# A change to a kernel

A Trainium2 kernel in raw Bass. Each change is traced through the code before it is run; then its result is given, and at the end why.

## The inputs

From the reference program:

~~~python
D_MODEL = 1024
BATCH = 1
SEQ = 256
DEPTH = 2
N_EVEN = (DEPTH + 1) // 2
N_ODD = DEPTH // 2
D_HYENA = D_MODEL // 2
HYENA_ORDER = 2
SHORT_CONV = 3
FILTER_EMB = 33
FILTER_ORDER = 64
DECAY_FAST_PCT = 0.3
DECAY_SLOW_PCT = 1.5
DECAY_TARGET = 1e-2
HEAD_DIM = 64
N_Q_HEADS = (D_MODEL - D_HYENA) // HEAD_DIM
N_KV_HEADS = 2
WINDOW = 128
BLOCK = 128
D_IN0 = (HYENA_ORDER + 1) * D_HYENA + (N_Q_HEADS + 2 * N_KV_HEADS) * HEAD_DIM
RWKV_HEAD = 64
RWKV_HEADS = D_MODEL // RWKV_HEAD
LORA_W = 64
LORA_A = 64
LORA_G = 160
GN_EPS = 64e-5
D_FF = 2816
NORM_EPS = 1e-6
kernel_name = 'hybrid_hyena_swa_rwkv7_macaron_encoder'
~~~

The reference program's inputs, by name, type and shape:

~~~text
x: float32 [1, 256, 1024]
ffn1_norm: float32 [2, 1024]
ffn1_wg: float32 [2, 1024, 2816]
ffn1_wu: float32 [2, 1024, 2816]
ffn1_wd: float32 [2, 2816, 1024]
mix_norm: float32 [2, 1024]
ffn2_norm: float32 [2, 1024]
ffn2_wg: float32 [2, 1024, 2816]
ffn2_wu: float32 [2, 1024, 2816]
ffn2_wd: float32 [2, 2816, 1024]
ab_w_in: float32 [1, 1024, 2304]
ab_conv_w: float32 [1, 3, 1536]
ab_conv_b: float32 [1, 1536]
hy_f1_w: float32 [1, 33, 64]
hy_f1_b: float32 [1, 64]
hy_f2_w: float32 [1, 64, 64]
hy_f2_b: float32 [1, 64]
hy_f3_w: float32 [1, 64, 64]
hy_f3_b: float32 [1, 64]
hy_f4_w: float32 [1, 64, 1024]
hy_sin_freq: float32 [1, 64]
hy_bias: float32 [1, 512]
attn_q_norm: float32 [1, 64]
attn_k_norm: float32 [1, 64]
attn_sink: float32 [1, 8]
ab_w_out: float32 [1, 1024, 1024]
rw_mu: float32 [1, 6, 1024]
rw_w_r: float32 [1, 1024, 1024]
rw_w_k: float32 [1, 1024, 1024]
rw_w_v: float32 [1, 1024, 1024]
rw_w_o: float32 [1, 1024, 1024]
rw_w0: float32 [1, 2, 1024]
rw_w1: float32 [1, 2, 1024, 64]
rw_w2: float32 [1, 2, 64, 1024]
rw_a0: float32 [1, 2, 1024]
rw_a1: float32 [1, 2, 1024, 64]
rw_a2: float32 [1, 2, 64, 1024]
rw_g1: float32 [1, 1024, 160]
rw_g2: float32 [1, 160, 1024]
rw_k_k: float32 [1, 1024]
rw_k_a: float32 [1, 1024]
rw_r_k: float32 [1, 16, 64]
rw_ln_w: float32 [1, 1024]
rw_ln_b: float32 [1, 1024]
~~~

## The kernel

This version passes the check below. Parts that the changes do not touch are left out, as marked.

~~~python
import math
from contextlib import ExitStack
import numpy as np
import concourse.bass as bass
from concourse import mybir
P = 128
C = 1024
L = 256
CT = C // P
F = 2816
FT = F // P
HT = 4
NQ, NKV, HD = 8, 2, 64
LORA_G = 160
CH = 64
NCH = L // CH
NU = 2 * NCH
# ... lines 18 to 52 left out
_cn = [("ones", P), ("ident", P), ("istack", CH), ("blockones", P), ("sel", CT * 16), ("selt", CT * P), ("perm", P),
       ("first", 2 * CH), ("first_incl", 2 * P), ("strict_incl", 2 * P), ("level", len(LEVELS) * 2 * CH), ("reset", L)]
# ... lines 55 to 69 left out
def build(nc, io):
# ... lines 71 to 77 left out
    with ctx:
# ... lines 79 to 87 left out
        raw = sb("raw", [P, 2, 3 * BLK])
# ... lines 89 to 105 left out
        bank = [gu_bank[:, i // 2, i % 2, :] for i in range(4)]
# ... lines 107 to 138 left out
        def parts(s):
            n = blocks_in(s) if isinstance(s, int) else 3
            return ((n - 1) * BLK, n * BLK) if n > 1 else (BLK // 2, BLK)
        def split_hi(act, s, slot=None, uses=None):
# ... lines 143 to 145 left out
            act.wait_ge(blocks_done, 3 * s - 3) if not (isinstance(s, int) and s < 2) else None
# ... lines 147 to 162 left out
        def pool_ffn(pool, s0):
# ... lines 164 to 166 left out
            elif s0 != S_FFN[1]:
# ... lines 168 to 184 left out
        def three(out_ap, lo_off, slot, xh, xl, start, stop, rows=slice(0, P), m=P, **kw):
# ... lines 186 to 208 left out
        def pe_down(pe, slot, b, par_, first, last=False):
# ... lines 210 to 390 left out
        def dve_ffn(dve, n, s0, q0, own):
# ... lines 392 to 394 left out
            both = rstd[:, :].rearrange("p (o t) -> p o t", o=1).broadcast_to([P, 2, L])
# ... lines 396 to 398 left out
            def rest(f, o):
                if isinstance(f, int) and f == 0:
                    dve.wait_ge(rstd_ready, n + 1)
                dve.wait_ge(gsum_ready, q0 + f + 1)
                nc.vector.tensor_tensor(gus[o], gus[o], both, ALU.mult).then_inc(gs_ready, 1)
# ... lines 404 to 644 left out
        def pe_mix0(pe):
# ... lines 646 to 650 left out
            def proj(j):
# ... lines 652 to 655 left out
                elif j > 4:
# ... lines 657 to 692 left out
            def scores(h):
# ... lines 694 to 699 left out
                r = slice(HD * (h % 2), HD * (h % 2) + HD)
# ... lines 701 to 713 left out
            def values(h):
# ... lines 715 to 717 left out
                elif h % 2 == 0:
                    pe.wait_ge(mix_hl, h // 2)
                kv, r = h // 4, slice(HD * (h % 2), HD * (h % 2) + HD)
# ... lines 721 to 738 left out
            for j in range(18):
# ... lines 740 to 742 left out
                elif j > 1:
# ... lines 744 to 806 left out
        def act_mix0(act):
# ... lines 808 to 830 left out
            for j in range(18):
# ... lines 832 to 859 left out
                elif m < 17:
# ... lines 861 to 872 left out
        def dve_mix0(dve, own):
            tt, stt, ts = nc.vector.tensor_tensor, nc.vector.scalar_tensor_tensor, nc.vector.tensor_scalar
# ... lines 875 to 884 left out
            def evacuate(j):
# ... lines 886 to 889 left out
                tt(u_home(j), u_home(j) if j < 3 else ub(j), rstd[:, :], ALU.mult).then_inc(u_ready, 1)
# ... lines 891 to 902 left out
            def norm():
                dve.wait_ge(bc_done, 1)
                for j in range(5):
# ... lines 906 to 908 left out
                    else:
                        own(ts(UQ[:, j, :], UQ[:, j, :], pcol("k_gain"), HD ** -0.5, ALU.mult, ALU.mult))
                        own.settle()
                        tt(KN[:, 0, :], UQ[:, j, :], half(BCAST[j], j), ALU.mult).then_inc(qn_ready, 1)
# ... lines 913 to 923 left out
            def shares(h):
                o = h % 2
                dve.wait_ge(ex_ready, h + 1)
                own(tt(aden, asum, aes, ALU.add))
# ... lines 928 to 933 left out
            def values(t):
                dve.wait_ge(mix_hh, t + 1)
                tt(AL[:, t, :], bank[2][:, 0:L], AH[:, t, :].bitcast(fp32), ALU.subtract).then_inc(mix_hl, 1)
            def times_filter(k):
                dve.wait_ge(zf_done, k + 1)
                for n in range(4):
                    i, o = ((0, 0), (1, 1), (0, 1), (1, 0))[n]
                    own(tt(TM[:, n, :], HRI[:, i, k, :], SPEC[k][o][:, :], ALU.mult))
                own.settle()
                own(tt(YRI[0][:, k, :], TM[:, 0, :], TM[:, 1, :], ALU.subtract))
                ins = tt(YRI[1][:, k, :], TM[:, 2, :], TM[:, 3, :], ALU.add)
# ... lines 945 to 974 left out
            for c in range(HT):
# ... lines 976 to 983 left out
                tt(y, y, UC[:, c, :], ALU.mult).then_inc(ym_ready, 1)
# ... lines 985 to 1017 left out
        def per_unit(n=NU, w=CH, pools=None):
            return splace(n * w, pools).rearrange("p (u s) -> p u s", s=w)
        def pair(n=NU, w=CH):
            return [per_unit(n, w), per_unit(n, w, fixed)]
        CE = splace(2 * L, front)
        AR = [per_unit(NU, 2 * CH, pools).rearrange("p u (i t) -> p u i t", i=2) for pools in (front, fixed)]
        BQ = pair(NU, 2 * CH)
        AQ, KTK, BTK = pair(), pair(), pair()
# ... lines 1026 to 1029 left out
        BB, KD = ([splace(2 * L, front), splace(2 * L, odd[2:])] for _ in range(2))
        TQ = splace(2 * NU * CH, odd[1:2]).rearrange("p (z i c s) -> p z i c s", z=2, i=2, c=NCH)
        ABD = splace(NU * CH, odd[2:]).rearrange("p (z c s) -> p z c s", z=2, c=NCH)
        zpools = [[scan3, 4 * L, 0]] + odd + fixed
        XL = [splace(NU * CH, odd[2:] if n < 3 else odd[1:2]).rearrange("p (z c s) -> p z c s", z=2, c=NCH)
              for n in range(len(LEVELS))]
        ZB = [splace(NU * CH, zpools).rearrange("p (z c s) -> p z c s", z=2, c=NCH) for _ in LEVELS[:-1]]
        ZB.append(splace(NU * CH // 2, zpools).rearrange("p (z c s) -> p z c s", z=2, c=NCH))
# ... lines 1038 to 1045 left out
        blockones, istack = ccols("blockones", P), ccols("istack", CH)
        def mask64(name, off):
            return ccols(name, CH, off).rearrange("p (o s) -> p o s", o=1).broadcast_to([P, NCH, CH])
        def mask(name, z):
            return ccols(name, P, z * P).rearrange("p (o s) -> p o s", o=1).broadcast_to([P, NCH, P])
        def by_unit(a):
            return a.rearrange("p (u t) -> p u t", t=CH)
# ... lines 1053 to 1055 left out
        k_read, rp_read, va_read, vd_read = sem("k_read"), sem("rp_read"), sem("va_read"), sem("vd_read")
# ... lines 1057 to 1064 left out
        tm_ready, rb_ready, bo_done, bo_read = sem("tm_ready"), sem("rb_ready"), sem("bo_done"), sem("bo_read")
        kd_ready, al_ready, be_ready, vc_ready = sem("kd_ready"), sem("al_ready"), sem("be_ready"), sem("vc_ready")
        tr_done, tr_ready, a_done, a_ready = sem("tr_done"), sem("tr_ready"), sem("a_done"), sem("a_ready")
        aq_done, aq_read, bq_done, abd_ready = sem("aq_done"), sem("aq_read"), sem("bq_done"), sem("abd_ready")
        xl_ready, z_done, zb_ready, d_done, t_ready = (sem(n) for n in "xl_ready z_done zb_ready d_done t_ready".split())
# ... lines 1070 to 1075 left out
        g_done, gt_ready, gn_n = sem("g_done"), sem("gt_ready"), sem("gn_n")
# ... lines 1077 to 1089 left out
        def pe_row_block(pe, slot, b, outs, i, k, wait=None):
# ... lines 1091 to 1105 left out
        def pe_lora_out(pe, slot, b, k):
            for m in range(4):
                for i in range(2):
                    for z in range(2):
# ... lines 1110 to 1113 left out
                        elif q == 4:
                            pe.wait_ge(hid_ready, 4)
                        elif q % 4 == 0:
                            pe.wait_ge(lr_ready, q - 4)
                        r = slice(64 * z, 64 * z + 64)
# ... lines 1119 to 1122 left out
        def pe_mix1(pe):
            pe_stats(pe, 4)
            for g, (name, k) in enumerate(MIX1_ORDER):
# ... lines 1126 to 1130 left out
                elif name == "r":
                    pe_row_block(pe, slot, b, RB4, CT + k, k)
                elif name == "v":
# ... lines 1134 to 1138 left out
                elif name == "l":
# ... lines 1140 to 1157 left out
            pe.wait_ge(va_read, 1)
# ... lines 1159 to 1165 left out
                pe_y(pe, CT - 1, 1, i)
                if i < 3:
                    pe_spread(pe, i + 2)
            pe_groupnorm(pe)
        def tiles(body):
            for t in range(CT):
                body(t, t % 2, t > 0, t < CT - 1)
        def units(i):
            return (i, 2 * NCH - 1 - i)
        def heads(dst, cols, w, x, start=True, stop=True):
            for h in range(2):
                r = slice(HD * h, HD * h + HD)
                last = nc.tensor.matmul(dst[r, cols], w[r], x[r], start=start, stop=stop)
            return last
        def both(p, u):
            return AR[p][:, u].rearrange("p i t -> p (i t)")
        def side(a, n, h):
            b = LEVELS[n]
            return a.rearrange("p (k h b) -> p k h b", h=2, b=b)[:, :, h, :]
        def late(z):
            return 1 - z
        def halves(h, cross):
            a, b = slice(HD * h, HD * h + HD), slice(HD * (1 - h), HD * (1 - h) + HD)
            return (a, b) if cross else (a, a)
        def crossed(dst, cols, w, x):
            for h in range(2):
                r, o = halves(h, True)
                last = nc.tensor.matmul(dst[o, cols], w[r], x[r], start=True, stop=True)
            return last
        def side_heads(dst, at, n, w, x, cross):
            for h in range(2):
                r, o = halves(h, cross)
                out_ = dst[o, at:at + CH // 2].rearrange("p (k b) -> p k b", b=LEVELS[n])
                last = nc.tensor.matmul(out_, w[r], x[r], start=True, stop=True)
            return last
        def at64(n, w=CH):
            return slice(n * w, (n + 1) * w)
        def pe_bonus(pe, t):
            pe.wait_ge(rb_ready, t + 1)
            nc.tensor.matmul(bank[7][:, 0:L], blockones, RB, start=True, stop=True).then_inc(bo_done, 1)
# ... lines 1206 to 1214 stand in the diff
                last = heads(bank[7], at64(c), src[:, c], istack)
            return last
        def pe_r_wait(pe, t, i):
            if i:
                pe.wait_ge(s_ready, 6 * t + 2 * i)
                pe.wait_ge(uu_ready, 4 * t + i)
            else:
                pe.wait_ge(tr_ready, 3 * t + 3)
                pe.wait_ge(t_ready, 12 * t + 12)
                pe.wait_ge(a_ready, 2 * t + 2)
        def pe_r(pe, p, i, z, value):
            u = units(i)[z]
            if value:
                return heads(bank[4], at64(z), BQ[p][:, u, 0:CH], VTK[p][:, u % NCH], start=i == 0)
            return heads(bank[4], at64(z), AR[p][:, u, 0], SCH[i % 2][:, z], stop=False)
        def pe_r_whole(pe, t, p, i):
            pe_r_wait(pe, t, i)
            for z in range(2):
                if i:
                    pe_r(pe, p, i, z, False)
                last = pe_r(pe, p, i, z, True)
            last.then_inc(r_done, 1)
        def pe_u(pe, t, i):
            pe.wait_ge(r_ready, 4 * t + i + 1)
            if i == 0:
                pe.wait_ge(qf_ready, 2 * t + 2)
            for z, u in enumerate(units(i)):
                last = heads(bank[4], at64(2 + z), QF[:, u], RCH[:, z])
            last.then_inc(uu_done, 1)
        def pe_s(pe, t, p, i):
            if i == NCH - 1:
                return
            pe.wait_ge(uu_ready, 4 * t + i + 1)
            for z, u in enumerate(units(i)):
                dst, cols = bank[4], at64(4 + z)
                if i:
                    heads(dst, cols, istack, SCH[i % 2][:, z], stop=False)
                heads(dst, cols, KTK[p][:, u], VTK[p][:, u % NCH], start=i == 0, stop=False)
                last = heads(dst, cols, BTK[p][:, u], UCH[:, z], start=False)
            last.then_inc(s_done, 1)
        def pe_y(pe, t, p, i):
            if i == 0:
                pe.wait_ge(yt_ready, t + 1)
                pe.wait_ge(gn_c, t) if t else None
                pe.wait_ge(gn_root, 1) if t == CT - 2 else None
            pe.wait_ge(uu_ready, 4 * t + i + 1)
            for z, u in enumerate(units(i)):
                c = u % NCH
                heads(bank[6], at64(c), VTK[p][:, c], BQ[p][:, u, CH:P], start=i == 0 and z == 0, stop=False)
                if i:
# ... lines 1265 to 1271 stand in the diff
            beta, kappa = by_unit(BB[p]), by_unit(KD[p])
            pe.wait_ge(al_ready, 2 * t + 2)
            pe.wait_ge(be_ready, 2 * t + 1)
            if not (isinstance(t, int) and t == 0):
                pe.wait_ge(t_ready, 12 * t)
            for z in range(2):
                for c in range(NCH):
                    u = z * NCH + c
                    last = heads(DBANK[z], at64(c, P), beta[:, u], both(p, u))
                last.then_inc(aq_done, 1)
            for z in range(2):
                if z == 1 and t > 1:
                    pe.wait_ge(gn_c, t - 1)
                elif z == 1 and t == 0:
                    pe.wait_ge(vd_read, 2)
                for c in range(NCH):
                    u = z * NCH + c
# ... lines 1289 to 1306 stand in the diff
                pe.wait_ge(xl_ready, 10 * t + 2 * n + z + 1)
                pe.wait_ge(t_ready, 12 * t + 2 * n + z + 1)
            def update(n, z):
                pe.wait_ge(zb_ready, 10 * t + 2 * n + z + 1)
                if n == 0:
                    pe.wait_ge(aq_read, 2 * t + z + 1)
                for c in range(NCH):
                    if n < len(LEVELS) - 1:
                        side_heads(ZBANK[z], P + c * CH // 2, n, ZB[n][:, z, c], side(TQ[:, z, 0, c], n, 1 - late(z)), False)
                        zb = side(ZB[n][:, z, c], n, late(z))
                    else:
                        zb = ZB[n][:, z, c].rearrange("p (k b) -> p k b", k=1)
                    last = side_heads(DBANK[z], P + c * CH // 2, n, TQ[:, z, 0, c], zb, True)
                last.then_inc(d_done, 1)
            for n in range(len(LEVELS)):
                step = chunks and n < NCH
                if step and n:
                    pe_r_wait(pe, t - 1, n)
                zee_wait(n, 0)
                for c in range(NCH):
                    last = zee(n, 0, c)
                    if step and n:
                        r = pe_r(pe, q, n, c // 2, c % 2 == 1)
                last.then_inc(z_done, 1)
                if step and n:
                    r.then_inc(r_done, 1)
                zee_wait(n, 1)
                if not ahead and n == 0:
# ... lines 1335 to 1347 stand in the diff
                    pe_u(pe, t - 1, n)
                update(n, 0)
                if n == 0:
                    pe_tr_wait(pe, t, 0)
                    pe_tr(pe, p, 0, range(NCH)).then_inc(tr_done, 1)
                if step:
                    pe_s(pe, t - 1, q, n)
                if n == 3:
                    if step:
                        pe_y(pe, t - 1, q, n)
                    pe.wait_ge(tr_ready, 3 * t + 3)
                    pe_bonus(pe, t)
                update(n, 1)
# ... lines 1361 to 1369 stand in the diff
        def act_operands(act, t, part):
            A, cp = nc.scalar.activation, ACT.Copy
            if part == 0:
                if not (isinstance(t, int) and t == 0):
                    act.wait_ge(al_ready, 2 * t)
                for z in range(2):
                    last = A(KAT[:, z * L:(z + 1) * L], tile_of(AG, t, z), ACT.Identity,
                             bias=small[:, bass.ds(24 + t, 1)], scale=par[:, bass.ds(COL["k_a"] + t, 1)])
                last.then_inc(ka_ready, 1)
            elif part == 1:
                if not (isinstance(t, int) and t == 0):
                    act.wait_ge(tr_done, 3 * t - 2)
                A(VC[:, :, :], tile_of(V, t).rearrange("p (c s) -> p c s", c=NCH), cp).then_inc(vc_ready, 1)
                act.wait_ge(c_ready, t + 1)
                if not (isinstance(t, int) and t == 0):
                    act.wait_ge(be_ready, 2 * t)
                A(E1[:, :], CE[:, :], ACT.Exp, scale=-DECAY).then_inc(e_ready, 1)
                A(E3[:, :], CI[:, :], ACT.Exp, scale=DECAY).then_inc(e_ready, 1)
            elif part == 2:
                act.wait_ge(kd_ready, t + 1)
                A(E2[:, :], CI[:, :], ACT.Exp, scale=-DECAY).then_inc(e_ready, 1)
        def act_etot(act, t, p):
            A = nc.scalar.activation
            ci = CI[:, :].rearrange("p (z c t) -> p z c t", z=2, c=NCH)
            for z in range(2):
                last = A(etot[p][:, z * NCH:(z + 1) * NCH], ci[:, z, :, (CH - 1) if z == 0 else 0], ACT.Exp, scale=-DECAY)
            last.then_inc(e_ready, 1)
        def act_tr(act, t, p, n):
            act.wait_ge(tr_done, 3 * t + n + 1)
            dst = (VTK, KTK, BTK)[n][p]
            src = bank[7][:, 0:(NCH if n == 0 else NU) * CH].rearrange("p (c s) -> p c s", s=CH)
            nc.scalar.activation(dst[:, :, :], src, ACT.Copy).then_inc(tr_ready, 1)
        def act_s(act, t, p, i):
            if i == NCH - 1:
                return
            act.wait_ge(s_done, 3 * t + i + 1)
            for z, u in enumerate(units(i)):
                nc.scalar.activation(SCH[(i + 1) % 2][:, z, :], bank[4][:, at64(4 + z)], ACT.Copy, scale=etot[p][:, u:u + 1])\
                    .then_inc(s_ready, 1)
        def act_tile(act, t, p, chunks, ahead):
            A, cp, q = nc.scalar.activation, ACT.Copy, 1 - p
            for z in range(2):
                act.wait_ge(a_done, 2 * t + z + 1)
                A(ABD[:, z], z_bank(z), cp).then_inc(abd_ready, 1)
            if ahead:
                act_operands(act, t + 1, 0)
            if chunks:
                act.wait_ge(e_ready, 4 * t)
            for n in range(len(LEVELS)):
                step = chunks and n < NCH
                for z in range(2):
                    act.wait_ge(z_done, 10 * t + 2 * n + z + 1)
                    if n == 0 and t == 0 and z == 0:
                        act.wait_ge(zb_clear, 1)
                    zb = ZB[n][:, z].rearrange("p c s -> p (c s)")
                    if n < len(LEVELS) - 1:
                        zb = side(zb, n, late(z))
                    else:
                        zb = zb.rearrange("p (k b) -> p k b", b=LEVELS[n])
                    A(zb, ZBANK[z][:, 0:P].rearrange("p (k b) -> p k b", b=LEVELS[n]), cp).then_inc(zb_ready, 1)
                if not ahead and n == 0:
                    act_head_root(act, 0, bank[6])
                if n < 3:
# ... lines 1433 to 1440 stand in the diff
                    act_high(act, 0)
            for z in range(2):
                act.wait_ge(t_ready, 12 * t + 10 + z - 1)
                keep = side(TQ[:, z, 1].rearrange("p c s -> p (c s)"), len(LEVELS) - 1, 1 - late(z))
                A(side(QF[:, z * NCH:(z + 1) * NCH, :].rearrange("p c s -> p (c s)"), len(LEVELS) - 1, 1 - late(z)), keep, cp)\
                    .then_inc(qf_ready, 1)
            if t:
                act_gate(act, t)
                act_square_y(act, t - 1)
            if t == CT - 2:
                A(small[:, 61:62], eps6[:, 1:2], ACT.Sqrt)
# ... lines 1452 to 1464 stand in the diff
            own(nc.vector.tensor_copy(small[:, 32:36], p1[:, :, CH - 1]))
            own.settle()
            own(tt(p1, small[:, 32:36].rearrange("p (c o) -> p c o", o=1).broadcast_to([P, NCH, CH]), p1, ALU.subtract))
            own.settle()
            tt(CI[:, z2], CE[:, z2], tile_of(LW, t, 1), ALU.add).then_inc(c_ready, 1)
        def dve_kb(dve, own, t, p):
            tt = nc.vector.tensor_tensor
            dve.wait_ge(ka_ready, t + 1)
            if not (isinstance(t, int) and t < 2):
                dve.wait_ge(tr_done, 3 * t - 3)
            for z in range(2):
                own(tt(BB[p][:, z * L:(z + 1) * L], tile_of(AG, t, z), tile_of(KK, t), ALU.mult))
                ins = tt(KD[p][:, z * L:(z + 1) * L], KAT[:, z * L:(z + 1) * L], tile_of(K, t), ALU.mult)
                if z == 0:
                    own(ins)
            ins.then_inc(kd_ready, 1)
        def dve_rb(dve, t):
            dve.wait_ge(tm_ready, t + 1)
            nc.vector.scalar_tensor_tensor(out=RB, in0=tile_of(R, t), scalar=par[:, bass.ds(COL["r_k"] + t, 1)], in1=TMPK,
                                           op0=ALU.mult, op1=ALU.mult).then_inc(rb_ready, 1)
        def dve_bonus(dve, t):
            dve.wait_ge(bo_done, t + 1)
            dve.wait_ge(kd_ready, t + 1)
            nc.vector.scalar_tensor_tensor(out=tile_of(K, t), in0=bank[7][:, 0:L], scalar=0.5, in1=tile_of(V, t),
                                           op0=ALU.mult, op1=ALU.mult).then_inc(bo_read, 1)
        def dve_alpha(dve, t, p):
            c4 = lambda a: a.rearrange("p (c t) -> p c t", c=NCH)
            dve.wait_ge(e_ready, 4 * t + 1)
            for z in range(2):
                ins = nc.vector.scalar_tensor_tensor(out=AR[p][:, z * NCH:(z + 1) * NCH, 0, :], in0=c4(tile_of(KK, t)),
                                                     scalar=-1.0, in1=c4(E1[:, z * L:(z + 1) * L]), op0=ALU.mult, op1=ALU.mult)
            ins.then_inc(al_ready, 1)
            dve.wait_ge(e_ready, 4 * t + 3)
            for z in range(2):
                ins = nc.vector.tensor_tensor(AR[p][:, z * NCH:(z + 1) * NCH, 1, :], c4(tile_of(R, t)),
                                              c4(E2[:, z * L:(z + 1) * L]), ALU.mult)
            ins.then_inc(al_ready, 1)
        def dve_rc(dve, t, i):
            dve.wait_ge(r_done, 4 * t + i + 1)
            nc.vector.tensor_copy(RCH[:, :, :], bank[4][:, 0:P].rearrange("p (z v) -> p z v", z=2)).then_inc(r_ready, 1)
        def dve_uc(dve, t, i):
            dve.wait_ge(uu_done, 4 * t + i + 1)
            nc.vector.tensor_copy(UCH[:, :, :], bank[4][:, P:2 * P].rearrange("p (z v) -> p z v", z=2)).then_inc(uu_ready, 1)
        def dve_yt(dve, t):
            dve.wait_ge(y_done, 4 * t + 4)
            dve.wait_ge(rb_ready, t + 1)
            nc.vector.tensor_scalar(tile_of(R, t), bank[6][:, 0:L], 1.0, None, ALU.mult).then_inc(yt_ready, 1)
        def both_sides(a, b, h):
            w = NCH * CH
            first, step = (0, w + b) if h else (b, w - b)
            return bass.AP(a.tensor, a.offset + first, [[a.ap[0][0], P], [step, 2], [2 * b, w // (2 * b)], [1, b]])
        def dve_tile(dve, t, p, chunks, ahead, own):
            tt, q = nc.vector.tensor_tensor, 1 - p
# ... lines 1518 to 1528 stand in the diff
                       ALU.mult))
                own.settle()
                tq = TQ[:, z].rearrange("p i c s -> p (i c) s")
# ... lines 1532 to 1543 stand in the diff
                    dve_rc(dve, t - 1, n)
                for z in range(2):
                    if z == 0 and step:
                        dve_uc(dve, t - 1, n)
                    dve.wait_ge(d_done, 10 * t + 2 * n + z + 1)
                    dve.wait_ge(t_ready, 12 * t + 2 * n + z + 1)
                    b = LEVELS[n]
                    if n < len(LEVELS) - 1:
                        tq = both_sides(TQ[:, z], b, late(z))
                        tt(tq, tq, gu_bank[:, z, :, P:L].rearrange("p i (k b) -> p i k b", b=b), ALU.add).then_inc(t_ready, 1)
                    else:
# ... lines 1555 to 1567 stand in the diff
                        dve_yt(dve, t - 1)
# ... lines 1569 to 1580 stand in the diff
                nc.gpsimd.tensor_tensor(UC[:, 8 + c, :], UC[:, 8 + c, :], UC[:, 4 + c, :], ALU.mult).then_inc(z_ready, 1)
            for s in range(1, 4):
                split_last(pool, S_IN + s, order=s == 1)
            gate(0)
            split_last(pool, S_IN + 4)
            gate(1)
            split_last(pool, S_IN + 5)
            gate(2)
            gate(3)
            for s in range(S_OUT, S_FFN[1]):
                split_last(pool, s)
        def pool_last(pool):
            pool.wait_ge(qf_ready, 2 * CT)
            pool.wait_ge(t_ready, 12 * CT)
            for b, hi, lo in ((1, hi_ready, lo_ready), (2, hi_last, lo_last)):
                c = slice(b * BLK, (b + 1) * BLK)
                pool.wait_ge(hi, S_O + 2)
                pool.wait_ge(lo, S_O + 1)
                nc.gpsimd.tensor_tensor(WL[:, 1, c], raw[:, 1, c], WH[:, 1, c].bitcast(fp32), ALU.subtract).then_inc(lo, 1)
            for s in range(S_O + 2, S_FFN[3]):
                split_last(pool, s)
        def pool_operands(pool, t, p, part):
            g = nc.gpsimd.tensor_tensor
            if part == 0:
                pool.wait_ge(kd_ready, t + 1)
                pool.wait_ge(e_ready, 4 * t + 2)
                g(BB[p], BB[p], E3, ALU.mult).then_inc(be_ready, 1)
            else:
                if not (isinstance(t, int) and t == 0):
                    pool.wait_ge(bo_done, t)
                g(TMPK, KD[p][:, 0:L], KD[p][:, L:2 * L], ALU.add).then_inc(tm_ready, 1)
                pool.wait_ge(tm_ready, t + 1)
                g(KD[p], KD[p], E3, ALU.mult).then_inc(be_ready, 1)
        def pool_tile(pool, t, p, ahead):
            for n in range(len(LEVELS)):
                for z in range(2):
                    if n == 0:
                        pool.wait_ge(abd_ready, 2 * t + z + 1)
                    elif n == 1:
                        pool.wait_ge(t_ready, 12 * t + 2)
                    nc.gpsimd.tensor_tensor(XL[n][:, z], ABD[:, z], mask64("level", (z * len(LEVELS) + n) * CH), ALU.mult)\
                        .then_inc(xl_ready, 1)
            if ahead:
                for part in range(2):
                    pool_operands(pool, t + 1, 1 - p, part)
        def act_mix1(act):
# ... lines 1627 to 1654 left out
            def decays(k):
                for q in range(16 * k, 16 * k + 16):
# ... lines 1657 to 1659 left out
                    elif q % 4 == 0:
# ... lines 1661 to 1696 left out
            act_operands(act, 0, 0)
# ... lines 1698 to 1700 left out
            act_operands(act, 0, 2)
            act_etot(act, 0, 0)
            act.wait_ge(blocks_done, 3 * S_O)
            A(V[:, 4 * L:6 * L], VB[2][:, :], cp).then_inc(va_read, 1)
            A(V[:, 2 * L:4 * L], VB[1][:, :], cp).then_inc(va_read, 1)
# ... lines 1706 to 1718 left out
        def dve_mix1(dve, own):
            V_ = nc.vector
            tt, ts, stt = V_.tensor_tensor, V_.tensor_scalar, V_.scalar_tensor_tensor
# ... lines 1722 to 1724 left out
            def low_last(n):
# ... lines 1726 to 1729 left out
                tt(WL[:, s % 2, cut:end], raw[:, s % 2, cut:end], WH[:, s % 2, cut:end].bitcast(fp32), ALU.subtract)\
                    .then_inc(lo_last, 1)
            def normed(k):
# ... lines 1733 to 1735 left out
                own(tt(XX[:, k, :], H[:, k, 0:L], H[:, k, 2:L + 2], ALU.add))
# ... lines 1737 to 1746 left out
            def lo(i):
                dve.wait_ge(mx_hh, i + 1)
                tt(HL[:, i % 4, :], xi[:, i % 4, :], HH[:, i % 4, :].bitcast(fp32), ALU.subtract).then_inc(mx_hl, 1)
# ... lines 1750 to 1755 left out
            def lo_triple(j):
                dve.wait_ge(xt_hh, j + 1)
                tt(TL[j // 2 % 2][:, j % 2, :, :], XT[:, j % 4, :, :], TH[:, j % 4, :, :].bitcast(fp32), ALU.subtract)\
# ... lines 1759 to 1770 left out
            for k in range(1, CT):
# ... lines 1772 to 1781 left out
                elif k < 6:
                    mix(k)
                    lo(k)
            for n in range(2, RKV_STEPS):
# ... lines 1786 to 1793 left out
                if n == 8:
                    for i in range(2):
                        dve.wait_ge(lr_hi, i + 1)
                        tt(PL[:, i, :], HID[:, i, :], PH[:, i, :].bitcast(fp32), ALU.subtract).then_inc(lr_lo, 1)
# ... lines 1798 to 1807 left out
            dve_prefix(dve, own, 0)
            dve.wait_ge(lr_hi, 3)
            tt(GL[:, :, :], GS[:, :, :], GH[:, :, :].bitcast(fp32), ALU.subtract).then_inc(lr_lo, 1)
# ... lines 1811 to 1826 left out
            dve.wait_ge(va_read, 2)
# ... lines 1828 to 1851 left out
        def pe_mean(pe, j):
            pe.wait_ge(yt_ready, j + 2)
            nc.tensor.matmul(bank[6][:, 0:L], blockones, ytile(j), start=True, stop=True).then_inc(gn_mean, 1)
        def pe_gate(pe, t):
            pe.wait_ge(bo_read, t + 1)
# ... lines 1857 to 1869 left out
        def pe_spread(pe, j):
            pe.wait_ge(gn_rec, 1 if j < CT - 2 else 2)
            if j == 2:
                pe.wait_ge(gt_ready, CT)
            elif j:
                pe.wait_ge(gn_n, 1 if j == 1 else 2 if j == 3 else j - 1)
            nc.tensor.matmul(SPREADB[j][:, 0:L], selt[:, j, :], HRN[:, 1, :], start=True, stop=True).then_inc(gn_bc, 1)
        def pe_o(pe, k, ms):
            step, b = O_AT[k]
            s = S_O + step
            if ms[0] == 0:
# ... lines 1881 to 1883 left out
                elif k == 1:
                    pe.wait_ge(row_lo, 1)
                elif k == 2:
                    pe.wait_ge(lo_ready, S_O + 2)
                elif k == 3:
# ... lines 1889 to 1891 left out
            for m in ms:
# ... lines 1893 to 1896 left out
                elif k == CT - 1 and m == 1:
                    last.then_inc(down_first, 1)
        def pe_groupnorm(pe):
            every = range(CT)
            pe_o(pe, 2, every)
            pe_mean(pe, CT - 1)
# ... lines 1903 to 1911 left out
        def act_gate(act, t):
            A = nc.scalar.activation
            act.wait_ge(g_done, t + 1)
            if t == 1:
                A(GT[:, 0:2, :], bank[7][:, :].rearrange("p (j t) -> p j t", t=L), ACT.Copy).then_inc(gt_ready, 2)
            else:
                A(GT[:, t, :], bank[7][:, 0:L], ACT.Copy).then_inc(gt_ready, 1)
            for j in ((t - 1, t) if t == CT - 1 else (t - 1,)):
                act.wait_ge(bo_read, j + 1)
# ... lines 1921 to 1927 left out
        def act_high(act, j):
# ... lines 1929 to 1931 left out
            elif j == 1:
                act.wait_ge(y_done, 4 * (CT - 1))
            elif j == 4:
                act.wait_ge(y_done, 4 * CT)
            nc.scalar.activation(HH[:, hslot(5, j), :], ytile(j), ACT.Copy).then_inc(mix_hh, 1)
        def act_row_high(act, b):
# ... lines 1938 to 1941 left out
            c = slice(b * BLK, (b + 1) * BLK)
# ... lines 1943 to 1952 left out
        def dve_center(dve, j):
            dve.wait_ge(gn_mean, j + 1)
            nc.vector.scalar_tensor_tensor(out=ytile(j), in0=bank[6][:, 0:L], scalar=-1.0 / HD, in1=ytile(j),
                                           op0=ALU.mult, op1=ALU.add).then_inc(gn_c, 1)
# ... lines 1957 to 1961 left out
        def dve_normal(dve, own, j):
            tt, y = nc.vector.tensor_tensor, ytile(j)
            dve.wait_ge(gn_bc, j + 1)
            nc.vector.scalar_tensor_tensor(out=y, in0=y, scalar=pcol("ln_w", j), in1=SPREADB[j][:, 0:L], op0=ALU.mult,
                                           op1=ALU.mult).then_inc(gn_n, 1)
            dve.wait_ge(gn_n, j + 1)
            dve.wait_ge(gn_af, j + 1)
            own(tt(y, y, K[:, j * L:(j + 1) * L], ALU.add))
            own.settle()
            dve.wait_ge(gt_ready, j + 1)
            tt(y, y, GT[:, j, :], ALU.mult).then_inc(ym_ready, 1)
# ... lines 1973 to 1982 left out
        def dve_groupnorm(dve, own):
# ... lines 1984 to 1986 left out
            next_lo(dve, S_O + 2)
            dve_center(dve, CT - 1)
            dve_low(dve, 4)
            dve_normal(dve, own, 5)
            dve_low(dve, 5)
            dve_head_rec(dve, 1)
            for j in (6, 7):
                dve_normal(dve, own, j)
                dve_low(dve, j)
            next_lo(dve, S_O + 3)
            next_lo(dve, S_O + 4)
        def dve_o(dve, j):
            bank_done(dve, S_O + 3, 3, j)
            nc.vector.tensor_tensor(X[:, 2 * j:2 * j + 2, :], OB[j][:, :].rearrange("p (a n) -> p a n", a=2),
                                    X[:, 2 * j:2 * j + 2, :], ALU.add).then_inc(x_ready, 1)
        @block.sync
        def _(sp):
            def fetch(dst, src, full):
                sp.dma_start(dst, src).then_inc(full, 16)
            def hpart(a, b):
                return hcst[:, HC[a]:b], hconst_d[:, HC[a]:b]
            fetch(par[:, :], par_d, par_full)
            fetch(*hpart("feat", NHC), feat_full)
            fetch(fw[:, 0:3 * FO], fw_d[:, 0:3 * FO], feat_full)
            fetch(X[:, :, :], xT, x_full)
            sp.dma_start(raw[:, 0, 0:2 * BLK], stream[0, :, 0:2 * BLK]).then_inc(raw_full[0], 16)
            fetch(fw[:, 3 * FO:NFW], fw_d[:, 3 * FO:NFW], fw_full)
            fetch(*hpart("window", HC["feat"]), win_full)
            fetch(cst[:, 0:P], const_d[:, 0:P], ones_full)
            sp.dma_start(raw[:, 1, :], stream[1]).then_inc(raw_full[1], 16)
            fetch(*hpart("cos", HC["icos"]), dft_full)
            fetch(*hpart("icos", HC["window"]), rest_full)
            fetch(cst[:, P:NCONST], const_d[:, P:NCONST], rest_full)
            def load(s, u):
                sp.dma_start(raw[:, u, :], stream[s]).then_inc(raw_full[u], 16)
            for first, end in ((2, S_O + 1), (S_O + 3, STEPS)):
                if first == S_O + 3:
                    sp.wait_ge(lo_ready, S_O + 1)
                    sp.wait_ge(lo_last, S_O + 1)
                    load(S_O + 2, 0)
                    sp.wait_ge(tr_done, 3 * CT)
                    sp.wait_ge(xl_ready, 10 * CT)
                    sp.wait_ge(z_done, 10 * CT - 4)
                    load(S_O + 1, 1)
                    sp.wait_ge(row_lo, 1)
                n = (end - first) // 2
                if n <= 0:
                    continue
                with sp.Fori(0, n) as i:
                    for u in range(2):
                        sp.wait_ge(lo_ready, 2 * i + (first - 1 + u))
                        sp.wait_ge(lo_last, 2 * i + (first - 1 + u))
                        load(2 * i + (first + u), (first + u) % 2)
                for s in range(first + 2 * n, end):
                    sp.wait_ge(lo_ready, s - 1)
                    sp.wait_ge(lo_last, s - 1)
                    load(s, s % 2)
            for j in range(4):
                sp.wait_ge(x_ready, 4 * (len(NORM_TILES) - 1) + j + 1)
                sp.dma_start(out[:, 2 * j:2 * j + 2, :], X[:, 2 * j:2 * j + 2, :]).then_inc(stored, 16)
            sp.wait_ge(stored, 64)
        @block.tensor
        def _(pe):
            pe.wait_ge(feat_full, 32)
            pe_filter(pe)
            pe_ffn(pe, 0, S_FFN[0], 0)
            pe_mix0(pe)
            pe_ffn(pe, 2, S_FFN[1], FT)
            pe_ffn(pe, 3, S_FFN[2], 2 * FT)
            pe_mix1(pe)
            pe_ffn(pe, 5, S_FFN[3], 3 * FT)
        @block.scalar
        def _(act):
            act.wait_ge(eps_ready, 1)
            nc.scalar.activation(small[:, 60:61], eps6[:, 0:1], ACT.Sin)
            act_filter_sin(act, 0)
            next_hi(act, 0)
            act_filter_sin(act, 1)
            act_norm_in(act, 0, ("ffn1_norm", 0))
            act_squares(act)
            act_ffn(act, 0, S_FFN[0], 0)
            act_norm_in(act, 1, ("mix_norm", 0))
            act_mix0(act)
            next_hi(act, S_OUT + 3)
            act_norm_in(act, 2, ("ffn2_norm", 0))
            act_ffn(act, 2, S_FFN[1], FT)
            act_norm_in(act, 3, ("ffn1_norm", CT))
# ... lines 2074 to 2120 left out
def _consts():
# ... lines 2122 to 2126 left out
    put("istack", np.tile(np.eye(CH), (2, 1)))
# ... lines 2128 to 2133 left out
    t, s = np.arange(CH)[:, None], np.arange(CH)[None, :]
    for z in range(2):
        pair = (t // 2 == s // 2) & ((t > s) if z == 0 else (t < s))
        before = (s < t) if z == 0 else (s > t)
        incl = np.tile((before | (s == t)).T * 1.0, (2, 1))
        put("first", np.tile(pair * 1.0, (2, 1)), z * CH)
        put("first_incl", np.concatenate([np.tile(pair.T * 1.0, (2, 1)), incl], 1), z * P)
        put("strict_incl", np.concatenate([np.tile(before.T * 1.0, (2, 1)), incl], 1), z * P)
        for n, b in enumerate(LEVELS):
            m = (t // (2 * b) == s // (2 * b)) & ((t // b > s // b) if z == 0 else (t // b < s // b))
            put("level", np.tile(m * 1.0, (2, 1)), (z * len(LEVELS) + n) * CH)
    put("reset", np.tile((np.arange(L) % CH != 0) * 1.0, (P, 1)))
    return c
def _hconsts():
# ... lines 2148 to 2157 left out
    tt = (t.astype(f32) / f32(L - 1)).astype(f32)
    deltas = np.abs(np.linspace(math.log(1e-2) / 1.5, math.log(1e-2) / 0.3, 512).astype(f32))
    put("window", np.exp((-tt[:, None] * deltas[None, :]).astype(np.float64)))
# ... lines 2161 to 2165 left out
    feat = np.concatenate([tt[:, None], np.cos(ang), -np.sin(ang)], axis=1)
    c[:FILTER_EMB, HC["feat"]:HC["feat"] + L] = feat.T
    return c
def _blocks(i):
# ... lines 2170 to 2189 left out
    both = lambda w: np.concatenate([w[0], w[1]], axis=-1)
# ... lines 2191 to 2194 left out
    lora_in[:, :P], lora_in[:, P:2 * P] = both(i["rw_w1"][0]), both(i["rw_a1"][0])
# ... lines 2196 to 2252 left out
~~~

## The check

Each version is built for the chip and then run in the instruction-level simulator with its race detector on. The run must end, and the outputs must be finite and agree with the reference within bounds. A version can fail by a data race, a semaphore race, a deadlock, NaN or inf, wrong values, a read of memory that it has not written, or a refusal by the build. The simulator fills memory that was never written with NaN and refuses most reads of bytes that still belong to an earlier tile.

## Change 1, to the kernel above

~~~diff
--- before.py
+++ after.py
@@ -1206,9 +1206,12 @@
         def pe_tr_wait(pe, t, n):
             if n:
                 pe.wait_ge(tr_ready, 3 * t + n)
+                pe.wait_ge(be_ready, 2 * t + 2)
             else:
-                pe.wait_ge(a_ready, 2 * t + 2)
                 pe.wait_ge(vc_ready, t + 1)
+                pe.wait_ge(va_read, 2)
+                pe.wait_ge(bo_read, t)
+                pe.wait_ge(gt_ready, t) if t > 1 else None
         def pe_tr(pe, p, n, cs):
             src = (VC, by_unit(KD[p]), by_unit(BB[p]))[n]
             for c in cs:
@@ -1265,7 +1268,7 @@
                     heads(bank[6], at64(c), SCH[i % 2][:, z], AR[p][:, u, 1], start=False, stop=False)
                 last = heads(bank[6], at64(c), UCH[:, z], AQ[p][:, u], start=False, stop=i == NCH - 1 and z == 1)
             last.then_inc(y_done, 1)
-        ZBANK, DBANK, BQBANK = (bank[0], bank[2]), (bank[1], bank[3]), (bank[5], bank[7])
+        ZBANK, DBANK = (bank[0], bank[2]), (bank[1], bank[3])
         CBANK = (bank[4], bank[6])
         def pe_tile(pe, t, p, chunks, ahead):
             q = 1 - p
@@ -1289,18 +1292,14 @@
                     heads(ZBANK[z], at64(c), AR[p][:, u, 0], beta[:, u])
                     last = crossed(CBANK[z], at64(c), AR[p][:, u, 0], beta[:, u])
                 last.then_inc(a_done, 1)
-            pe.wait_ge(be_ready, 2 * t + 2)
-            if isinstance(t, int) and t == 0:
-                pe.wait_ge(va_read, 2)
-            else:
-                pe.wait_ge(a_ready, 2 * t)
-                pe.wait_ge(bo_read, t)
-                pe.wait_ge(gt_ready, t) if t > 1 else None
-            for z in range(2):
-                for c in range(NCH):
-                    u = z * NCH + c
-                    last = heads(BQBANK[z], at64(c, P), kappa[:, u], both(p, u))
-                last.then_inc(bq_done, 1)
+            def kappa_wait(z):
+                pe.wait_ge(be_ready, 2 * t + 2)
+                pe.wait_ge(a_ready, 2 * t + z)
+                if z == 0 and not ahead:
+                    pe.wait_ge(gn_n, 1)
+            def kappa_product(z, c):
+                u = z * NCH + c
+                return heads(bank[5], at64(c, P), kappa[:, u], both(p, u))
             def zee(n, z, c):
                 return side_heads(ZBANK[z], c * CH // 2, n, XL[n][:, z, c], side(TQ[:, z, 1, c], n, late(z)), True)
             def zee_wait(n, z):
@@ -1335,13 +1334,21 @@
                     pe_ss(pe, bank[6], range(CT - 2))
                 if n in (1, 2):
                     pe_tr_wait(pe, t, n)
+                elif n > 2:
+                    kappa_wait(n - 3)
                 for c in range(NCH):
                     last = zee(n, 1, c)
                     if n in (1, 2):
-                        tr = pe_tr(pe, p, n, (2 * c, 2 * c + 1))
+                        other = pe_tr(pe, p, n, (2 * c, 2 * c + 1))
+                    elif n > 2:
+                        other = kappa_product(n - 3, c)
                 last.then_inc(z_done, 1)
                 if n in (1, 2):
-                    tr.then_inc(tr_done, 1)
+                    other.then_inc(tr_done, 1)
+                elif n > 2:
+                    other.then_inc(bq_done, 1)
+                if t and n == 4:
+                    pe_mean(pe, t - 1)
                 if step and n == 0:
                     pe_r_whole(pe, t - 1, q, 0)
                 if step:
@@ -1361,9 +1368,10 @@
                 if step and n < 3:
                     pe_y(pe, t - 1, q, n)
                 if not ahead and n in (2, 4):
+                    if n == 4:
+                        pe.wait_ge(a_ready, 2 * CT)
                     pe_spread(pe, n // 2 - 1)
             if t:
-                pe_mean(pe, t - 1)
                 pe_gate(pe, t)
         def tile_of(a, j, z=0, n=1):
             return a[:, bass.ds(z * CT * L + j * L, L)]
@@ -1433,8 +1441,8 @@
                     act_tr(act, t, p, n)
                 if step:
                     act_s(act, t - 1, q, n)
-                if ahead and n in (1, 2):
-                    act_operands(act, t + 1, n)
+                if ahead and n in (2, 3):
+                    act_operands(act, t + 1, n - 1)
                 if ahead and n == 3:
                     act_etot(act, t + 1, q)
                 if not ahead and n == 3:
@@ -1452,13 +1460,17 @@
         def z_bank(z):
             return ZBANK[z][:, 0:NCH * CH].rearrange("p (c s) -> p c s", s=CH)
         def dve_prefix(dve, own, t):
-            tt, z2 = nc.vector.tensor_tensor, slice(L, 2 * L)
+            dve_sums_in_chunk(dve, own, t)
+            dve_sums_past_chunk(dve, own, t)
+        def dve_sums_in_chunk(dve, own, t):
             if not (isinstance(t, int) and t == 0):
                 dve.wait_ge(e_ready, 4 * t)
                 dve.wait_ge(al_ready, 2 * t)
             for z in range(2):
                 own(nc.vector.tensor_tensor_scan(out=(CI if z == 0 else CE)[:, z * L:(z + 1) * L], data0=ccols("reset", L),
                                                  data1=tile_of(LW, t, z), initial=0.0, op0=ALU.mult, op1=ALU.add))
+        def dve_sums_past_chunk(dve, own, t):
+            tt, z2 = nc.vector.tensor_tensor, slice(L, 2 * L)
             own.settle()
             own(tt(CE[:, 0:L], CI[:, 0:L], tile_of(LW, t, 0), ALU.subtract))
             p1 = CE[:, z2].rearrange("p (c t) -> p c t", c=NCH)
@@ -1518,11 +1530,19 @@
             eye = istack.rearrange("p (o s) -> p o s", o=1).broadcast_to([P, 2 * NCH, CH])
             def units_of(b):
                 return b[:, :].rearrange("p (c s) -> p c s", c=NCH)
+            def key_mask(z):
+                tt(AQ[p][:, z * NCH:(z + 1) * NCH, :], units_of(DBANK[z])[:, :, CH:P], mask64("first_incl", z * P + CH),
+                   ALU.mult).then_inc(aq_read, 1)
+            def query_mask(z):
+                dve.wait_ge(bq_done, 2 * t + z + 1)
+                tt(BQ[p][:, z * NCH:(z + 1) * NCH, :], units_of(bank[5]), mask("strict_incl", z), ALU.mult).then_inc(a_ready, 1)
             for z in range(2):
                 dve.wait_ge(aq_done, 2 * t + z + 1)
                 if t:
                     dve.wait_ge(qf_ready, 2 * t + z - 1)
                 own(tt(TQ[:, z, 1], units_of(DBANK[z])[:, :, 0:CH], mask64("first_incl", z * P), ALU.mult))
+                if z == 0:
+                    key_mask(0)
             for z in range(2):
                 dve.wait_ge(a_done, 2 * t + z + 1)
                 own(tt(TQ[:, z, 0], CBANK[z][:, 0:L].rearrange("p (c s) -> p c s", c=NCH), mask64("first", z * CH),
@@ -1532,12 +1552,7 @@
                 tt(tq, tq, eye, ALU.add).then_inc(t_ready, 1)
             if chunks:
                 dve_rc(dve, t - 1, 0)
-            for z in range(2):
-                tt(AQ[p][:, z * NCH:(z + 1) * NCH, :], units_of(DBANK[z])[:, :, CH:P], mask64("first_incl", z * P + CH),
-                   ALU.mult).then_inc(aq_read, 1)
-            for z in range(2):
-                dve.wait_ge(bq_done, 2 * t + z + 1)
-                tt(BQ[p][:, z * NCH:(z + 1) * NCH, :], units_of(BQBANK[z]), mask("strict_incl", z), ALU.mult).then_inc(a_ready, 1)
+            key_mask(1)
             for n in range(len(LEVELS)):
                 step = chunks and n < NCH
                 if step and n:
@@ -1555,13 +1570,17 @@
                         tt(side(QF[:, z * NCH:(z + 1) * NCH, :].rearrange("p u s -> p (u s)"), n, late(z)),
                            side(TQ[:, z, 1].rearrange("p c s -> p (c s)"), n, late(z)),
                            DBANK[z][:, P:L].rearrange("p (k b) -> p k b", b=b), ALU.add).then_inc(t_ready, 1)
+                if n > 2:
+                    query_mask(n - 3)
                 if ahead and n == 0:
-                    dve_prefix(dve, own, t + 1)
+                    dve_sums_in_chunk(dve, own, t + 1)
+                if ahead and n == 1:
+                    dve_sums_past_chunk(dve, own, t + 1)
                 if not ahead and n == 0:
                     dve_head_rec(dve, 0)
                 if not ahead and n == 2:
                     dve_normal(dve, own, 0)
-                if ahead and n == 1:
+                if ahead and n == 2:
                     dve_kb(dve, own, t + 1, q)
                 if n == 3:
                     if chunks:
@@ -1569,12 +1588,12 @@
                     if ahead:
                         dve_alpha(dve, t + 1, q)
                     dve_bonus(dve, t)
+                if t and n == 4:
+                    dve_center(dve, t - 1)
                 if ahead and n == 4:
                     dve_rb(dve, t + 1)
             if not ahead:
                 dve_low(dve, 0)
-            if t:
-                dve_center(dve, t - 1)
         def pool_mix0(pool):
             def gate(c):
                 pool.wait_ge(cz_ready, 2 * c + 2)
~~~

### Trace

1. Hunks in order.
- `pe_tr_wait`: n>0 gains `be_ready 2t+2`. n=0 drops `a_ready` and gains `va_read 2`, `bo_read t`, `gt_ready t`. This guards bank 7.
- `BQBANK` is removed, and bank 5 alone holds the kappa products.
- `pe_tile`: the up-front kappa block becomes `kappa_product(z, c)` at n=3 (z=0) and n=4 (z=1). It reads `KD[p]` and `AR[p]`, writes bank 5 and increments `bq_done`.
- `pe_mean(t-1)` moves to n=4 (bank 6). `pe_spread(1)` gains `a_ready 2*CT`.
- `act_tile`: operand parts 1 and 2 move from n=1,2 to n=2,3.
- `dve_prefix` is split in two (`CI`, `CE`, `small[32:36]`).
- `dve_tile`: `key_mask(0)` moves early and `key_mask(1)` follows `dve_rc`. `query_mask` is at n=3,4, the sums at n=0,1, `dve_kb` at n=2, and `dve_center` at n=4.

2. Is bank 5 safe with one buffer? At t=1, z=0 waits `a_ready 2`, so both tile-0 masks have been read. z=1 waits `a_ready 3`, which is `query_mask(0)` of tile 1. DVE issues that after its n=3 additions, whose `d_done` comes from PE's n=3 updates, before PE's n=4 wait. There is no cycle. At t=7, n=3, `gn_n 1` protects spread 0; `dve_normal(0)` runs at DVE n=2, after PE's `pe_spread(0)` at the end of n=2. Spread 1 waits `a_ready 16`, raised by DVE after n=4's `d_done`, which PE has already issued. The definition of `SPREADB` is left out.

3. Does bank 7 lose protection? At tile t, n=0, the transpose waits for the last bonus read (`bo_read t`) and the gate read (`gt_ready t`; at t=2 that is 2, from `act_gate(1)`, which adds two). In tile 0 it waits `va_read 2`. Since BQ no longer uses bank 7, dropping `a_ready` costs nothing. Transposes n=1,2 read `KD` and `BB` after `be_ready 2t+2`, and each waits for ACT's previous evacuation through `tr_ready 3t+n`.

4. Can the later operands deadlock? In tile t, DVE finishes `sums_past_chunk` at n=1 and raises `c_ready` to t+2. ACT part 1 at n=2 waits for exactly that, and for `tr_done 3t+1` from PE n=0. DVE `dve_kb` at n=2 waits `ka_ready t+2`, from ACT part 0 before its level loop. ACT part 2 at n=3 waits `kd_ready t+2`; DVE `dve_alpha` at n=3 waits `e_ready 4t+7`. ACT reaches this after `z_done 10t+8`, which PE issues in n=3 before anything that needs alpha. Pool needs `e_ready 4t+6` and `bo_done t+1`, both available by n=3. The chain runs forward.

5. Do the prefix sums overwrite live data? `sums_in_chunk(t+1)` at n=0 waits `e_ready 4t+4`, the four exponentials of tile t, and `al_ready 2t+2`. The second half starts with `own.settle()`, so the scan outputs have landed before they are read. No hazard appears.

6. Are AQ and BQ slots free when written? `key_mask(0)` of tile t writes `AQ[p]`, last read by `pe_y(t-2, 3)` in tile t-1. DVE's `dve_yt(t-2)` waited `y_done 4(t-1)`. `BQ[p]` is covered likewise. PE's first overwrite of each DBANK half waits `aq_read 2t+z+1`, and the increments remain in z order.

7. Does `pe_mean` disturb bank 6? It waits `yt_ready t+1`, meaning y of tile t-1 was evacuated. DVE centers after `gn_mean t`. The next C product in bank 6 waits `gn_c t` (argument t+1-1), and the next `pe_y` also waits for `gn_c`. Closed.

8. Kappa now reads `KD[p]` late, so who overwrites `KD` next? Between tiles it is `dve_kb(t+1, q)` in tile t, overwriting tile t-1's `KD[q]`. Its explicit `tr_done 3t` no longer covers kappa, but DVE has already passed `bq_done 2t` in `query_mask(1)` of tile t-1. The same wait covers `AR[q]`, and `dve_yt` adds the `y_done` needed before alpha. These are safe.

9. Is there another writer after the last tile? `KD` is `[splace(2 * L, front), splace(2 * L, odd[2:])]`. Tile 7 has p = 7 % 2 = 1, hence `KD[1]` in `odd[2:]`. The sync queue does:
`sp.wait_ge(tr_done, 3 * CT)`, `sp.wait_ge(xl_ready, 10 * CT)`, `sp.wait_ge(z_done, 10 * CT - 4)`, `load(S_O + 1, 1)`.
That is `tr_done 24`, `xl_ready 80`, `z_done 76`, then a DMA over all of `raw[:, 1, :]`.

The definition of `odd` is left out, but these waits match the occupants of `odd[2:]`. `BB[1]` ends at the last transpose (`tr_done 24`), `ABD` at Pool's last XL product (`xl_ready 80`), and `XL[0..2]` at n=2, z=1: 10·7+2·2+1+1 = 76. By contrast `XL[3]`, `XL[4]` and `TQ`, used later, live in `odd[1:2]`. The printed waits therefore place `odd[2:]` in raw slot 1.

10. Run the end with numbers. In tile 7, PE n=2 issues zee and the last transposes, giving `z_done 76` and `tr_done 24`. Pool can reach `xl_ready 80` once `t_ready 12*7+2` and `abd_ready 16` are met, well before n=3. The other sync conditions, `lo_ready` and `lo_last S_O+1`, concern the previous streamed weights. The load may then start at n=2.

PE afterwards performs `update(2, 0)`, `update(2, 1)` and spread 0, then at n=3 `kappa_product(0, c)` reading units 0..3 of `KD[1]`, and at n=4 `kappa_product(1, c)` reading units 4..7. The sync queue waits for neither `bq_done 15` nor 16.

11. Did the old order cover this? Yes: both kappa products for tile 7 were issued before its level loop. Matmuls complete in program order (the Trainium skill's TensorE page), so `z_done 76` implied they had read `KD[1]`. The move breaks that implication.

Does a DMA delay save it? First-byte latency is not an ordering. The Trainium skill's DMA page says the ordering available to a kernel author is a semaphore wait before the DMA is issued, and none stands between the kappa reads and this write. `pool_last` waits `t_ready 12*CT` only for its own work, so it does not delay the load.

12. Weighing. The PSUM and cross-tile paths close, and no wait cycle was found. The fault is the sync DMA into raw slot 1 against PE's tile-7 reads of `KD[1]` at n=3 and n=4. The missing edge exists on every schedule, so the race detector should report it; wrong BQ values would be only its consequence if the bytes land early. The remaining uncertainty is the unseen `odd` list, which the three matching waits pin down strongly. The forecast is a data race.

Verdict before the run: it fails with a data race (chance of passing: 7 in 100).

### Result

The version failed with a data race.

~~~text
RaceCondition: Single-core race (core 0)
READ(raw) without proper synchronization with prior op WRITE(raw) that updates raw_full1 to 720, but this READ only waited on raw_full1 >= 704. The prior op is SDMA packets on HWDGE queue of SP (qSPDynamicHW) engines 0,1,2,3,4,5,6,7,8,9,10,11,12,13,14,15 (#100 on engine 0).
Prior Instruction I-109 :  SP DMACopy wait:S[z_done]>=76 out=[dt.float32@raw_set+3072:[[6144, 128], [1, 3072]]] in=[dt.float32@stream_in_set+34996224:[[3072, 128], [1, 3072]]] queue=qSPDynamicHW mode=Copy oob_is_err=True cce_op=AluOpType.bypass single_packet=False ant_dge_precooked=True  update:S[raw_full1]+=16
Current Instruction I-7047 :  PE Matmult out=[dt.float32@bank5_set:[[512, 64], [1, 128]]] in=[dt.float32@scan2_51_set:[[4096, 64], [1, 128]], dt.float32@raw_set+3584:[[6144, 64], [1, 64]]] start_tensor_calc=True stop_tensor_calc=True tile_size=(64, 64) tile_position=(0, 0) 
~~~

## Trying a fix

Steps 9 to 11 found it: the prior write is `load(S_O + 1, 1)` behind `z_done` 76, taking `raw_full1` to 720; the reader, I-7047 on PE, is `kappa_product(0, 0)` into `bank5`, covered only to 704. The load must wait for `bq_done` 16.

~~~diff
--- before.py
+++ after.py
@@ -2047,4 +2047,5 @@
                     sp.wait_ge(xl_ready, 10 * CT)
                     sp.wait_ge(z_done, 10 * CT - 4)
+                    sp.wait_ge(bq_done, 2 * CT)
                     load(S_O + 1, 1)
                     sp.wait_ge(row_lo, 1)
~~~

Two increments in each of eight tiles give exactly 16, and the last comes with the final kappa read of `KD[1]`, so the load follows all of them. The new wait could close a cycle if something before that product needed the load; the printed level loops of tile 7 hold no wait on `raw_full`. What remains is a fault in levels 3 and 4 or in the group norm that this race hid, for instance in `SPREADB`, whose lines are left out. Chance of passing: 88 in 100.

The patched version passed the check.

The run confirms that no race, deadlock or wrong value remains in the simulator; the patched version was not run on a chip. The wait cures the fault and adds only the order that the buffer needs. It gives up the load's overlap with levels 3 and 4 of tile 7, up to the last kappa product, and keeps every line of the change. Every later printed load stands behind the new wait on the sync queue.

## Why change 1 failed

The rule that decides the case is on the Trainium skill's DMA page: the DMA engines do not wait on semaphores, so any wait that is to hold a transfer back must stand on the issuing sequencer before its dispatch. Before the change both kappa products of tile 7 stood ahead of its level loop, so in-order matmul completion let `z_done` 76, raised at the end of zee at n=2, cover them. Moved to n=3 and n=4, they come after that count. The chip has the same missing order and could multiply streamed weights in place of `KD[1]`; how often the bytes land early was not measured.

The trace in hindsight. The forecast was right. Steps 9 and 10 decided it: they placed `KD[1]` in raw slot 1 and set `z_done` 76 against reads at n=3 and n=4. Step 11 correctly named the lost cover. Step 9 inferred the left-out `odd` list from the three waits; the message settles that doubt, since the matmul operand lies inside the DMA's range. The pass of the patched version fits the closures of steps 2 to 8 in the simulator.

To carry over. When a read of a reused buffer moves later on its queue, list every later write to the buffer, DMAs included, and recount whether a wait in front of each still covers the moved read.
